# Transformer layer: sliding-window sink attention, gated feed-forward, two layer norms

A Trainium2 kernel in raw Bass, and a series of changes to it. Each change is traced through the code, then its result is given.

The kernel runs one post-norm layer on 512 tokens of width 2048, with every large matmul split into float32r high and low parts that are summed in PSUM. Five engine streams are ordered by hand through counting semaphores: sync loads weights into three `raw` slots, the scalar engine makes the high parts and exponentials, the vector engine makes the low parts, maxima and sums, gpsimd prepares constants, biases and the scaled residual, and the tensor engine multiplies. Attention loops over four key/value heads, interleaving query projection, scores, probability transposes and value products, then adds each head's output rows into `acc`. Banks 0 to 7 of `ps` are reused by all of these, so a bank may be written again only after a count shows that its readers are done. A second loop over feed-forward groups follows the same scheme, and layer normalisation closes each half.

## The inputs

The reference program's inputs, by name, type and shape:

~~~text
x: float32 [1, 512, 2048]
a_w_in: float32 [1, 2048, 2560]
a_sinks: float32 [1, 32]
a_w_out: float32 [1, 2048, 2048]
b_w_in: float32 [0, 2048, 7680]
b_w_out: float32 [0, 2048, 2048]
c_w_in: float32 [0, 2048, 3664]
c_w_out: float32 [0, 2048, 2048]
ln_g: float32 [1, 2, 2048]
ln_b: float32 [1, 2, 2048]
ffn_w_gate_up: float32 [1, 2048, 11264]
ffn_w_down: float32 [1, 5632, 2048]
~~~

## The kernel

This version passes the check below.

~~~python
from contextlib import ExitStack
import concourse.bass as bass
from concourse import mybir
F32 = mybir.dt.float32
F32R = mybir.dt.float32r
I32 = mybir.dt.int32
ALU = mybir.AluOpType
ACT = mybir.ActivationFunctionType
P = 128
LN_EPS = 1e-5
DEPTH = 1
ALPHA = (2 * DEPTH) ** 0.25
HEAD_DIM = 64
N_HEADS = 32
GQA = 8
WINDOW = 128
MASKED = 1.0e30
def trunk_layer(nc, x, w_in, sinks, w_out, ln_g, ln_b, w_gu, w_dn, out):
    S, D = x.shape[1], x.shape[2]
    Q_DIM = N_HEADS * HEAD_DIM
    KV_DIM = (w_in.shape[2] - Q_DIM) // 2
    FF = w_dn.shape[1]
    TT = S // P
    KD = D // P
    NN = D // 512
    KVH = N_HEADS // GQA
    TPJ = GQA // 2
    GC = 4
    NG = FF // P // GC
    HS = 1024
    A_UNITS = TPJ + 1 + NN
    B_UNITS = 2 * GC + NN
    assert S == 512 and D == 2048 and FF % (P * GC) == 0 and A_UNITS == 9 and B_UNITS == 12
    SCALE = HEAD_DIM ** -0.5
    SLOPE = [2.0 ** (-8.0 * (r + 1) / N_HEADS) for r in range(GQA)]
    SLOPE_STEP = 2.0 ** (-8.0 * GQA / N_HEADS)
    x_rows = x.rearrange("o (t p) d -> (o p) t d", p=P)
    out_rows = out.rearrange("o (t p) d -> (o p) t d", p=P)
    win_v = w_in.rearrange("o (k p) m -> (o p) k m", p=P)
    wout_v = w_out.rearrange("o (k p) m -> (o p) k m", p=P)
    wgu_v = w_gu.rearrange("o (k p) m -> (o p) k m", p=P)
    wdn_v = w_dn.rearrange("o (k p) m -> (o p) k m", p=P)
    with ExitStack() as ctx:
        def sb(name, shape, dt=F32):
            return ctx.enter_context(nc.sbuf_tensor(name, shape, dt))
        def sem(name):
            return ctx.enter_context(nc.semaphore(name))
        xt_hi = sb("xt_hi", [P, KD, S], F32R)
        xt_lo = sb("xt_lo", [P, KD, S], F32R)
        acc = sb("acc", [P, TT, D])
        raw = sb("raw", [P, 3, 2 * HS])
        w_hi = sb("w_hi", [P, 3, HS], F32R)
        w_lo = sb("w_lo", [P, 3, HS], F32R)
        ht_hi = sb("ht_hi", [P, 4, S], F32R)
        ht_lo = sb("ht_lo", [P, 4, S], F32R)
        ident = sb("ident", [P, P])
        eps = sb("eps", [P, 1])
        stats = sb("stats", [P, TT, NN * 6])
        meanvar = sb("meanvar", [P, TT, 2])
        std = sb("std", [P, TT])
        rstd = sb("rstd", [P, TT])
        with ExitStack() as a_ctx:
            def sa(name, shape, dt=F32):
                return a_ctx.enter_context(nc.sbuf_tensor(name, shape, dt))
            k_hi = sa("k_hi", [P, S], F32R)
            k_lo = sa("k_lo", [P, S], F32R)
            v_hi = sa("v_hi", [P, TT, 192], F32R)
            v_lo = sa("v_lo", [P, TT, 192], F32R)
            vt = sa("vt", [HEAD_DIM, S])
            q_st = sa("q_st", [P, 2, S], F32R)
            bias = sa("bias", [P, 2, 2, 256])
            prob = sa("prob", [P, 2, 2, 896])
            pt_hi = sa("pt_hi", [P, 2, 512], F32R)
            pt_lo = sa("pt_lo", [P, 2, 512], F32R)
            dist = sa("dist", [P, 256])
            dist_i = sa("dist_i", [P, 256], I32)
            sink_all = sa("sink_all", [P, N_HEADS])
            sink_j = sa("sink_j", [P, GQA])
            rmax = sa("rmax", [P, 2, 2, TT])
            negm = sa("negm", [P, 2, 2, TT])
            esink = sa("esink", [P, 2, 2, TT])
            rsum = sa("rsum", [P, 2, 2, TT])
            den = sa("den", [P, 2, 2, TT])
            rden = sa("rden", [P, 2, 2, TT])
        with ExitStack() as b_ctx:
            def sb2(name, shape, dt=F32):
                return b_ctx.enter_context(nc.sbuf_tensor(name, shape, dt))
            lng = sb2("lng", [P, D])
            lnb = sb2("lnb", [P, D])
            sg = sb2("sg", [P, S])
            hm = sb2("hm", [P, S])
        ps = ctx.enter_context(nc.psum_tensor("ps", [P, 8, 512], F32))
        SCORE_BANK = (4, 5)
        PT_BANK, PV_BANK = 6, 7
        A_BANKS = ([1, 2, 3, 0], [4, 5, 7, 6])
        A_BANKS_LAST = ([0, 1, 2, 3], [4, 5, 7, 6])
        B_BANKS = ([0, 1, 2, 3], [4, 5, 6, 7])
        x_in = [sem(f"x_in{t}") for t in range(TT)]
        raw_in = [sem(f"raw_in{s}") for s in range(3)]
        rawv_in = sem("rawv_in")
        sinks_in = sem("sinks_in")
        ln1_in = sem("ln1_in")
        ln2_in = sem("ln2_in")
        out_sent = sem("out_sent")
        consts = sem("consts")
        hi_made = sem("hi_made")
        lo_made = sem("lo_made")
        w_used = sem("w_used")
        xt_tr = sem("xt_tr")
        xt_hi_made = sem("xt_hi_made")
        xt_lo_made = sem("xt_lo_made")
        q_hi_made = sem("q_hi_made")
        q_lo_made = sem("q_lo_made")
        kv_hi_made = sem("kv_hi_made")
        k_lo_made = sem("k_lo_made")
        v_tr = sem("v_tr")
        v_hi_made = sem("v_hi_made")
        v_lo_made = sem("v_lo_made")
        sink_set = sem("sink_set")
        bias_set = sem("bias_set")
        dist_set = sem("dist_set")
        s_done = sem("s_done")
        s_read = sem("s_read")
        negm_made = sem("negm_made")
        exp_made = sem("exp_made")
        den_made = sem("den_made")
        rden_made = sem("rden_made")
        p_made = sem("p_made")
        pt_tr = sem("pt_tr")
        pt_hi_made = sem("pt_hi_made")
        pt_lo_made = sem("pt_lo_made")
        pv_done = sem("pv_done")
        o_hi_made = sem("o_hi_made")
        o_lo_made = sem("o_lo_made")
        a_sum = sem("a_sum")
        a_added = sem("a_added")
        b_sum = sem("b_sum")
        b_added = sem("b_added")
        stat_made = sem("stat_made")
        mean_made = sem("mean_made")
        std_made = sem("std_made")
        rstd_made = sem("rstd_made")
        centered = sem("centered")
        ln_made = sem("ln_made")
        sg_made = sem("sg_made")
        hm_made = sem("hm_made")
        h_hi_made = sem("h_hi_made")
        h_lo_made = sem("h_lo_made")
        waited_dve = sem("waited_dve")
        waited_pool = sem("waited_pool")
        waited_pe = sem("waited_pe")
        block = ctx.enter_context(nc.Block())
        def halves(third, off):
            return 6 * third + 2 * off
        def half_slot(off, h):
            return (2 * off + h) % 3
        def block_cols(b):
            return max(256 * b - 128, 0), 256 * b
        @block.sync
        def _(sp):
            def load(third, off, src, wait=True):
                if wait:
                    sp.wait_ge(lo_made, halves(third, off) - 4)
                n = src.shape[2]
                dst = raw[:, off % 3, :].rearrange("p (k n) -> p k n", n=n)
                sp.dma_start(dst, src).then_inc(raw_in[off % 3], 16)
            def load_q(third, off, j, i):
                load(third, off, win_v[:, :, bass.ds(512 * j + P * i, P)], wait=not first_units(third, off))
            def first_units(third, off):
                return isinstance(third, int) and 3 * third + off < 3
            def load_kv(third, off, j):
                if not first_units(third, off):
                    sp.wait_ge(lo_made, halves(third, off) - 4)
                dst = raw[:, off % 3, :].rearrange("p (k n) -> p k n", n=P)
                sp.dma_start(dst[:, :, 0:64], win_v[:, :, bass.ds(Q_DIM + 64 * j, 64)]).then_inc(raw_in[off % 3], 16)
                sp.dma_start(dst[:, :, 64:128], win_v[:, :, bass.ds(Q_DIM + KV_DIM + 64 * j, 64)])\
                  .then_inc(rawv_in, 16)
            def load_wout(third, off, j, n):
                load(third, off, wout_v[:, bass.ds(4 * j, 4), n * 512:(n + 1) * 512])
            for t in range(2):
                sp.dma_start(acc[:, t, :], x_rows[:, t, :]).then_inc(x_in[t], 16)
            load_kv(0, 0, 0)
            for t in range(2, TT):
                sp.dma_start(acc[:, t, :], x_rows[:, t, :]).then_inc(x_in[t], 16)
            load_q(0, 1, 0, 0)
            load_q(0, 2, 0, 1)
            with sp.Fori(0, KVH - 1) as j:
                third = 3 * j
                load_q(third, 3, j, 2)
                load_q(third, 4, j, 3)
                load_kv(third, 5, j + 1)
                for n in range(NN):
                    load_wout(third, 6 + n, j, n)
                load_q(third, 10, j, 4)
                load_q(third, 11, j, 5)
            j, third = KVH - 1, 3 * (KVH - 1)
            load_q(third, 3, j, 2)
            load_q(third, 4, j, 3)
            for n in range(NN):
                load_wout(third, 5 + n, j, n)
            sp.wait_ge(o_lo_made, TPJ * KVH)
            sp.dma_start(lng[:, :], ln_g[0, 0, :].partition_broadcast(P)).then_inc(ln1_in, 16)
            sp.dma_start(lnb[:, :], ln_b[0, 0, :].partition_broadcast(P)).then_inc(ln1_in, 16)
            with sp.Fori(0, NG) as g:
                third = 4 * g + 12
                for c in range(GC):
                    load(third, 2 * c, wgu_v[:, :, bass.ds(512 * g + P * c, P)])
                    load(third, 2 * c + 1, wgu_v[:, :, bass.ds(FF + 512 * g + P * c, P)])
                for n in range(NN):
                    load(third, 2 * GC + n, wdn_v[:, bass.ds(4 * g, 4), n * 512:(n + 1) * 512])
            sp.wait_ge(ln_made, TT)
            sp.dma_start(lng[:, :], ln_g[0, 1, :].partition_broadcast(P)).then_inc(ln2_in, 16)
            sp.dma_start(lnb[:, :], ln_b[0, 1, :].partition_broadcast(P)).then_inc(ln2_in, 16)
            for t in range(TT):
                sp.wait_ge(ln_made, TT + t + 1)
                sp.dma_start(out_rows[:, t, :], acc[:, t, :]).then_inc(out_sent, 16)
            sp.wait_ge(out_sent, 16 * TT)
        @block.gpsimd
        def _(pool):
            nc.gpsimd.memset(ident[:, :], 0.0).then_inc(consts, 1)
            pool.wait_ge(consts, 1)
            nc.gpsimd.affine_select(out=ident[:, :], in_=ident[:, :], compare_op=ALU.not_equal, fill=1.0,
                                    base=0, pattern=[[-1, P]], channel_multiplier=1).then_inc(consts, 1)
            nc.gpsimd.memset(eps[:, :], LN_EPS).then_inc(consts, 1)
            nc.gpsimd.memset(v_hi[:, :, :].bitcast(F32), 0.0).then_inc(consts, 1)
            nc.gpsimd.memset(v_lo[:, :, :].bitcast(F32), 0.0).then_inc(consts, 1)
            nc.gpsimd.iota(dist_i[:, :], pattern=[[-1, 256]], base=P, channel_multiplier=1).then_inc(consts, 1)
            pool.wait_ge(consts, 6)
            nc.gpsimd.tensor_copy(dist[:, :], dist_i[:, :]).then_inc(consts, 1)
            pool.wait_ge(consts, 7)
            nc.gpsimd.affine_select(out=dist[:, :], in_=dist[:, :], compare_op=ALU.is_ge, fill=MASKED,
                                    base=P, pattern=[[-1, 256]], channel_multiplier=1).then_inc(consts, 1)
            pool.wait_ge(consts, 8)
            nc.gpsimd.affine_select(out=dist[:, :], in_=dist[:, :], compare_op=ALU.is_ge, fill=MASKED,
                                    base=WINDOW - 1 - P, pattern=[[1, 256]], channel_multiplier=-1).then_inc(consts, 1)
            pool.wait_ge(consts, 9)
            pool.wait_ge(sinks_in, 16)
            def kv_head(j, last):
                pool.wait_ge(exp_made, GQA * j)
                nc.gpsimd.tensor_copy(sink_j[:, :], sink_all[:, bass.ds(GQA * j, GQA)]).then_inc(sink_set, 1)
                for i in range(TPJ):
                    if i >= 2:
                        pool.wait_ge(s_read, 16 * j + 4 * (i - 1))
                    pool.sem_inc(waited_pool, 1)
                    for h in range(2):
                        step = nc.gpsimd.tensor_scalar(bias[:, i % 2, h, :], dist[:, :], -SLOPE[2 * i + h], None, ALU.mult)
                    step.then_inc(bias_set, 1)
                if not last:
                    pool.wait_ge(bias_set, TPJ * j + TPJ)
                    pool.sem_inc(waited_pool, 1)
                    nc.gpsimd.tensor_scalar(dist[:, :], dist[:, :], SLOPE_STEP, None, ALU.mult).then_inc(dist_set, 1)
                    pool.wait_ge(dist_set, j + 1)
            def scale_residual(phase, added):
                for t in range(TT):
                    pool.wait_ge(xt_tr, 16 * phase + 4 * t + 4)
                    nc.gpsimd.tensor_scalar(acc[:, t, :], acc[:, t, :], ALPHA, None, ALU.mult).then_inc(added, 1)
            scale_residual(0, a_added)
            with pool.Fori(0, KVH - 1) as j:
                kv_head(j, False)
            kv_head(KVH - 1, True)
            scale_residual(1, b_added)
        @block.scalar
        def _(act):
            def split_hi(third, off, h, first=False, kv=None):
                if h == 0:
                    act.wait_ge(raw_in[off % 3], 16 * (third + off // 3 + 1))
                    if kv is not None:
                        act.wait_ge(rawv_in, 16 * (kv + 1))
                if not first:
                    act.wait_ge(w_used, halves(third, off) + h - 2)
                nc.scalar.activation(w_hi[:, half_slot(off, h), :], raw[:, off % 3, h * HS:(h + 1) * HS],
                                     ACT.Copy).then_inc(hi_made, 1)
            def xt_evac(phase):
                for e in range(16):
                    t, q = divmod(e, 4)
                    act.wait_ge(xt_tr, 16 * phase + e + 1)
                    nc.scalar.activation(xt_hi[:, 4 * q:4 * q + 4, t * P:(t + 1) * P],
                                         ps[:, e % 8, :].rearrange("p (k n) -> p k n", n=P),
                                         ACT.Copy).then_inc(xt_hi_made, 1)
            def kv_evac(third, off, m):
                act.wait_ge(w_used, halves(third, off) + 2)
                nc.scalar.activation(k_hi[0:64, :], ps[0:64, 0, :], ACT.Copy)
                nc.scalar.activation(k_hi[64:128, :], ps[0:64, 0, :], ACT.Copy)
                nc.scalar.activation(vt[:, :], ps[64:128, 0, :], ACT.Copy).then_inc(kv_hi_made, 1)
            def v_evac(m):
                act.wait_ge(v_tr, m + 1)
                nc.scalar.activation(v_hi[:, :, 64:128], ps[:, PT_BANK, 0:256].rearrange("p (c d) -> p c d", d=64),
                                     ACT.Copy).then_inc(v_hi_made, 1)
            def q_evac(third, off, i):
                act.wait_ge(w_used, halves(third, off) + 2)
                nc.scalar.activation(q_st[0:64, 0, :], ps[0:64, i, :], ACT.Copy, scale=SCALE).then_inc(q_hi_made, 1)
                nc.scalar.activation(q_st[64:128, 1, :], ps[64:128, i, :], ACT.Copy, scale=SCALE).then_inc(q_hi_made, 1)
            def exps(a, i, h):
                act.wait_ge(negm_made, 2 * a + h + 1)
                nc.scalar.activation(esink[:, i % 2, h, :], negm[:, i % 2, h, :], ACT.Exp,
                                     bias=sink_j[:, 2 * i + h:2 * i + h + 1])
                for b in range(TT):
                    c0, own = block_cols(b)
                    c1 = own + 128
                    step = nc.scalar.activation(prob[:, i % 2, h, c0:c1], prob[:, i % 2, h, c0:c1], ACT.Exp,
                                                bias=negm[:, i % 2, h, b:b + 1],
                                                accum_out=rsum[:, i % 2, h, b:b + 1])
                step.then_inc(exp_made, 1)
            def pt_evac(b, y):
                n = 384 if y % 2 else 512
                if y >= 2:
                    act.wait_ge(pv_done, 4 * b + y - 1)
                act.wait_ge(pt_tr, 4 * b + y + 1)
                nc.scalar.activation(pt_hi[:, y % 2, 0:n], ps[:, PT_BANK, 0:n], ACT.Copy).then_inc(pt_hi_made, 1)
            def o_evac(b, i):
                act.wait_ge(pv_done, 4 * b + 4)
                nc.scalar.activation(ht_hi[:, i, :], ps[:, PV_BANK, :], ACT.Copy).then_inc(o_hi_made, 1)
            def attention(j, third, last):
                a = 4 * j
                split_hi(third, 2, 0)
                split_hi(third, 2, 1)
                for i in range(1, 4 if last else 5):
                    kv = j + 1 if (i == 3 and not last) else None
                    q_evac(third, i, i - 1)
                    if i >= 3:
                        o_evac(a + i - 3, i - 3)
                    split_hi(third, i + 2, 0, kv=kv)
                    if i >= 2:
                        pt_evac(a + i - 2, 0)
                    exps(a + i - 1, i - 1, 0)
                    if i >= 2:
                        pt_evac(a + i - 2, 1)
                    split_hi(third, i + 2, 1)
                    if i >= 2:
                        pt_evac(a + i - 2, 2)
                    exps(a + i - 1, i - 1, 1)
                    if i >= 2:
                        pt_evac(a + i - 2, 3)
                if last:
                    q_evac(third, 4, 3)
                    o_evac(a + 1, 1)
                    split_hi(third, 6, 0)
                    pt_evac(a + 2, 0)
                    exps(a + 3, 3, 0)
                    for y in (1, 2, 3):
                        pt_evac(a + 2, y)
                    o_evac(a + 2, 2)
                    exps(a + 3, 3, 1)
                    split_hi(third, 6, 1)
                    for y in range(4):
                        pt_evac(a + 3, y)
                    o_evac(a + 3, 3)
                else:
                    kv_evac(third, 5, j + 1)
                    o_evac(a + 2, 2)
                    pt_evac(a + 3, 0)
                    split_hi(third, 7, 0)
                    pt_evac(a + 3, 1)
                    pt_evac(a + 3, 2)
                    split_hi(third, 7, 1)
                    pt_evac(a + 3, 3)
                    o_evac(a + 3, 3)
                    v_evac(j + 1)
                first_row = 5 if last else 6
                for n in range(1, NN):
                    for h in range(2):
                        split_hi(third, first_row + n + 1, h)
            def layer_norm_std(which):
                for t in range(TT):
                    act.wait_ge(mean_made, TT * which + t + 1)
                    nc.scalar.activation(std[:, t:t + 1], meanvar[:, t, 1:2], ACT.Sqrt,
                                         bias=eps[:, :]).then_inc(std_made, 1)
            def ffn_group(g, third, last):
                for c in range(GC):
                    for h in range(2):
                        split_hi(third, 2 * c + 1, h)
                    act.wait_ge(w_used, halves(third, 2 * c) + 2)
                    nc.scalar.activation(sg[:, :], ps[:, 2 * c, :], ACT.Silu).then_inc(sg_made, 1)
                    for h in range(2):
                        split_hi(third, 2 * c + 2, h)
                    act.wait_ge(hm_made, 4 * g + c + 1)
                    nc.scalar.activation(ht_hi[:, c, :], hm[:, :], ACT.Copy).then_inc(h_hi_made, 1)
                for n in range(NN - 1 if last else NN):
                    for h in range(2):
                        split_hi(third, 2 * GC + n + 1, h)
            act.dma_start(sink_all[:, :], sinks[0, :].partition_broadcast(P)).then_inc(sinks_in, 16)
            xt_evac(0)
            split_hi(0, 0, 0, first=True, kv=0)
            split_hi(0, 0, 1, first=True)
            split_hi(0, 1, 0)
            split_hi(0, 1, 1)
            kv_evac(0, 0, 0)
            act.wait_ge(consts, 5)
            v_evac(0)
            with act.Fori(0, KVH - 1) as j:
                attention(j, 3 * j, False)
            attention(KVH - 1, 3 * (KVH - 1), True)
            layer_norm_std(0)
            xt_evac(1)
            with act.Fori(0, NG - 1) as g:
                ffn_group(g, 4 * g + 12, False)
            ffn_group(NG - 1, 4 * (NG - 1) + 12, True)
            layer_norm_std(1)
        @block.vector
        def _(dve):
            def split_lo(third, off, h):
                dve.wait_ge(hi_made, halves(third, off) + h + 1)
                nc.vector.tensor_tensor(w_lo[:, half_slot(off, h), :], raw[:, off % 3, h * HS:(h + 1) * HS],
                                        w_hi[:, half_slot(off, h), :].bitcast(F32), ALU.subtract).then_inc(lo_made, 1)
            def xt_evac(phase):
                for e in range(16):
                    t, q = divmod(e, 4)
                    dve.wait_ge(xt_hi_made, 16 * phase + e + 1)
                    nc.vector.tensor_tensor(xt_lo[:, 4 * q:4 * q + 4, t * P:(t + 1) * P],
                                            ps[:, e % 8, :].rearrange("p (k n) -> p k n", n=P),
                                            xt_hi[:, 4 * q:4 * q + 4, t * P:(t + 1) * P].bitcast(F32),
                                            ALU.subtract).then_inc(xt_lo_made, 1)
            def kv_evac(m):
                dve.wait_ge(kv_hi_made, m + 1)
                nc.vector.tensor_tensor(k_lo[0:64, :], ps[0:64, 0, :], k_hi[0:64, :].bitcast(F32), ALU.subtract)
                nc.vector.tensor_tensor(k_lo[64:128, :], ps[0:64, 0, :], k_hi[0:64, :].bitcast(F32),
                                        ALU.subtract).then_inc(k_lo_made, 1)
            def v_evac(m):
                dve.wait_ge(v_hi_made, m + 1)
                nc.vector.tensor_tensor(v_lo[:, :, 64:128], ps[:, PT_BANK, 0:256].rearrange("p (c d) -> p c d", d=64),
                                        v_hi[:, :, 64:128].bitcast(F32), ALU.subtract).then_inc(v_lo_made, 1)
            def q_evac(a, i):
                for h in range(2):
                    top = slice(64 * h, 64 * h + 64)
                    other = slice(64 - 64 * h, 128 - 64 * h)
                    dve.wait_ge(q_hi_made, 2 * a + h + 1)
                    nc.vector.scalar_tensor_tensor(out=q_st[other, h, :], in0=ps[top, i, :], scalar=SCALE,
                                                   in1=q_st[top, h, :].bitcast(F32), op0=ALU.mult,
                                                   op1=ALU.subtract).then_inc(q_lo_made, 1)
            def scores(a, i, group):
                h, half = divmod(group, 2)
                if group == 0:
                    dve.wait_ge(bias_set, a + 1)
                dve.wait_ge(s_done, 4 * a + group + 1)
                dve.sem_inc(waited_dve, 1)
                at = 0
                for b in (2 * half, 2 * half + 1):
                    n = 128 if b == 0 else 256
                    c0 = block_cols(b)[0]
                    step = nc.vector.tensor_tensor_reduce(
                        out=prob[:, i % 2, h, c0:c0 + n], in0=ps[:, SCORE_BANK[group % 2], at:at + n],
                        in1=bias[:, i % 2, h, 256 - n:256], scale=1.0, scalar=-3.0e38, op0=ALU.add, op1=ALU.max,
                        accum_out=rmax[:, i % 2, h, b:b + 1])
                    at += n
                step.then_inc(s_read, 1)
            def neg_max(j, i, h):
                if h == 0 and i == 0:
                    dve.wait_ge(sink_set, j + 1)
                dve.wait_ge(s_read, 16 * j + 4 * i + 2 * h + 2)
                nc.vector.tensor_scalar(negm[:, i % 2, h, :], rmax[:, i % 2, h, :], sink_j[:, 2 * i + h:2 * i + h + 1],
                                        -1.0, ALU.max, ALU.mult).then_inc(negm_made, 1)
            def normalise(a, i, h):
                hd = 2 * a + h + 1
                dve.wait_ge(exp_made, hd)
                nc.vector.tensor_tensor(den[:, i % 2, h, :], rsum[:, i % 2, h, :], esink[:, i % 2, h, :],
                                        ALU.add).then_inc(den_made, 1)
                dve.wait_ge(den_made, hd)
                nc.vector.reciprocal(rden[:, i % 2, h, :], den[:, i % 2, h, :]).then_inc(rden_made, 1)
                dve.wait_ge(rden_made, hd)
                for b in range(TT):
                    c0 = block_cols(b)[0]
                    n = 128 if b == 0 else 256
                    step = nc.vector.tensor_scalar(prob[:, i % 2, h, c0:c0 + n], prob[:, i % 2, h, c0:c0 + n],
                                                   rden[:, i % 2, h, b:b + 1], None, ALU.mult)
                step.then_inc(p_made, 1)
            def pt_evac(b, y):
                n = 384 if y % 2 else 512
                dve.wait_ge(pt_hi_made, 4 * b + y + 1)
                nc.vector.tensor_tensor(pt_lo[:, y % 2, 0:n], ps[:, PT_BANK, 0:n], pt_hi[:, y % 2, 0:n].bitcast(F32),
                                        ALU.subtract).then_inc(pt_lo_made, 1)
            def o_evac(b, i):
                dve.wait_ge(o_hi_made, b + 1)
                nc.vector.tensor_tensor(ht_lo[:, i, :], ps[:, PV_BANK, :], ht_hi[:, i, :].bitcast(F32),
                                        ALU.subtract).then_inc(o_lo_made, 1)
            def add_parts(turn, n, third, off, banks, summed, added, norm):
                base = 16 * turn
                for t in range(TT):
                    if t < TT - 1:
                        dve.wait_ge(summed, 12 * turn + 3 * n + t + 1)
                    else:
                        dve.wait_ge(w_used, halves(third, off) + 2)
                    part = acc[:, t, n * 512:(n + 1) * 512]
                    nc.vector.tensor_tensor(part, part, ps[:, banks[t], :], ALU.add).then_inc(added, 1)
                    if norm:
                        dve.wait_ge(added, 4 + base + 4 * n + t + 1)
                        nc.vector.bn_stats(stats[:, t, 6 * n:6 * n + 6], part).then_inc(stat_made, 1)
            def attention(j, third, last):
                a = 4 * j
                split_lo(third, 2, 0)
                split_lo(third, 2, 1)
                for i in range(1, 4 if last else 5):
                    q_evac(a + i - 1, i - 1)
                    if i >= 3:
                        o_evac(a + i - 3, i - 3)
                    split_lo(third, i + 2, 0)
                    if i >= 2:
                        pt_evac(a + i - 2, 0)
                    scores(a + i - 1, i - 1, 0)
                    scores(a + i - 1, i - 1, 1)
                    neg_max(j, i - 1, 0)
                    if i >= 2:
                        pt_evac(a + i - 2, 1)
                    split_lo(third, i + 2, 1)
                    normalise(a + i - 1, i - 1, 0)
                    scores(a + i - 1, i - 1, 2)
                    if i >= 2:
                        pt_evac(a + i - 2, 2)
                    scores(a + i - 1, i - 1, 3)
                    neg_max(j, i - 1, 1)
                    normalise(a + i - 1, i - 1, 1)
                    if i >= 2:
                        pt_evac(a + i - 2, 3)
                if last:
                    q_evac(a + 3, 3)
                    o_evac(a + 1, 1)
                    split_lo(third, 6, 0)
                    pt_evac(a + 2, 0)
                    scores(a + 3, 3, 0)
                    scores(a + 3, 3, 1)
                    neg_max(j, 3, 0)
                    pt_evac(a + 2, 1)
                    normalise(a + 3, 3, 0)
                    scores(a + 3, 3, 2)
                    pt_evac(a + 2, 2)
                    scores(a + 3, 3, 3)
                    neg_max(j, 3, 1)
                    pt_evac(a + 2, 3)
                    o_evac(a + 2, 2)
                    normalise(a + 3, 3, 1)
                    split_lo(third, 6, 1)
                    for y in range(4):
                        pt_evac(a + 3, y)
                    o_evac(a + 3, 3)
                else:
                    kv_evac(j + 1)
                    o_evac(a + 2, 2)
                    pt_evac(a + 3, 0)
                    split_lo(third, 7, 0)
                    pt_evac(a + 3, 1)
                    pt_evac(a + 3, 2)
                    split_lo(third, 7, 1)
                    pt_evac(a + 3, 3)
                    o_evac(a + 3, 3)
                    v_evac(j + 1)
                dve.wait_ge(a_added, 16 * j + 4)
                first_row = 5 if last else 6
                banks = A_BANKS_LAST if last else A_BANKS
                add_parts(j, 0, third, first_row, banks[0], a_sum, a_added, last)
                for n in range(1, NN):
                    for h in range(2):
                        split_lo(third, first_row + n + 1, h)
                    add_parts(j, n, third, first_row + n, banks[n % 2], a_sum, a_added, last)
            def layer_norm(which, loaded):
                done = TT * which
                for t in range(TT):
                    dve.wait_ge(stat_made, 16 * which + 12 + t + 1)
                    nc.vector.bn_aggr(meanvar[:, t, :], stats[:, t, :]).then_inc(mean_made, 1)
                dve.wait_ge(loaded, 32)
                for t in range(TT):
                    dve.wait_ge(std_made, done + t + 1)
                    nc.vector.reciprocal(rstd[:, t:t + 1], std[:, t:t + 1]).then_inc(rstd_made, 1)
                    dve.wait_ge(mean_made, done + t + 1)
                    nc.vector.scalar_tensor_tensor(out=acc[:, t, :], in0=acc[:, t, :], scalar=meanvar[:, t, 0:1],
                                                   in1=lng[:, :], op0=ALU.subtract, op1=ALU.mult).then_inc(centered, 1)
                    dve.wait_ge(rstd_made, done + t + 1)
                    dve.wait_ge(centered, done + t + 1)
                    nc.vector.scalar_tensor_tensor(out=acc[:, t, :], in0=acc[:, t, :], scalar=rstd[:, t:t + 1],
                                                   in1=lnb[:, :], op0=ALU.mult, op1=ALU.add).then_inc(ln_made, 1)
            def ffn_group(g, third, last):
                for c in range(GC):
                    for u in (2 * c + 1, 2 * c + 2):
                        for h in range(2):
                            split_lo(third, u, h)
                    dve.wait_ge(w_used, halves(third, 2 * c + 1) + 2)
                    dve.wait_ge(sg_made, 4 * g + c + 1)
                    nc.vector.tensor_tensor(hm[:, :], sg[:, :], ps[:, 2 * c + 1, :], ALU.mult).then_inc(hm_made, 1)
                    dve.wait_ge(h_hi_made, 4 * g + c + 1)
                    nc.vector.tensor_tensor(ht_lo[:, c, :], hm[:, :], ht_hi[:, c, :].bitcast(F32),
                                            ALU.subtract).then_inc(h_lo_made, 1)
                dve.wait_ge(b_added, 16 * g + 4)
                for n in range(NN):
                    if not (last and n == NN - 1):
                        for h in range(2):
                            split_lo(third, 2 * GC + n + 1, h)
                    add_parts(g, n, third, 2 * GC + n, B_BANKS[n % 2], b_sum, b_added, last)
            xt_evac(0)
            for off in range(2):
                for h in range(2):
                    split_lo(0, off, h)
            kv_evac(0)
            v_evac(0)
            with dve.Fori(0, KVH - 1) as j:
                attention(j, 3 * j, False)
            attention(KVH - 1, 3 * (KVH - 1), True)
            layer_norm(0, ln1_in)
            xt_evac(1)
            with dve.Fori(0, NG - 1) as g:
                ffn_group(g, 4 * g + 12, False)
            ffn_group(NG - 1, 4 * (NG - 1) + 12, True)
            layer_norm(1, ln2_in)
        @block.tensor
        def _(pe):
            def transpose_rows(phase):
                for e in range(16):
                    t, q = divmod(e, 4)
                    if q == 0:
                        if phase == 0:
                            pe.wait_ge(x_in[t], 16)
                        else:
                            pe.wait_ge(ln_made, t + 1)
                    if e >= 8:
                        pe.wait_ge(xt_lo_made, 16 * phase + e - 7)
                    for k in range(4):
                        kk = 4 * q + k
                        step = nc.tensor.transpose(ps[:, e % 8, k * P:(k + 1) * P],
                                                   acc[:, t, kk * P:(kk + 1) * P], ident[:, :])
                    step.then_inc(xt_tr, 1)
            def column_step(third, off, k, bank):
                h, kk = divmod(k, 8)
                s = half_slot(off, h)
                if kk == 0:
                    pe.wait_ge(lo_made, halves(third, off) + h + 1)
                hi = w_hi[:, s, kk * P:(kk + 1) * P]
                lo = w_lo[:, s, kk * P:(kk + 1) * P]
                nc.tensor.matmul(ps[:, bank, :], hi, xt_lo[:, k, :], start=(k == 0), stop=False)
                nc.tensor.matmul(ps[:, bank, :], hi, xt_hi[:, k, :], start=False, stop=False)
                step = nc.tensor.matmul(ps[:, bank, :], lo, xt_hi[:, k, :], start=False, stop=(k == KD - 1))
                if kk == 7:
                    step.then_inc(w_used, 1)
            def row_step(third, off, kk, t, bank, summed):
                h, half_k = divmod(kk, 2)
                s = half_slot(off, h)
                if half_k == 0 and t == 0:
                    pe.wait_ge(lo_made, halves(third, off) + h + 1)
                hi = w_hi[:, s, half_k * 512:(half_k + 1) * 512]
                lo = w_lo[:, s, half_k * 512:(half_k + 1) * 512]
                tok = slice(t * P, (t + 1) * P)
                nc.tensor.matmul(ps[:, bank, :], ht_hi[:, kk, tok], lo, start=(kk == 0), stop=False)
                nc.tensor.matmul(ps[:, bank, :], ht_hi[:, kk, tok], hi, start=False, stop=False)
                step = nc.tensor.matmul(ps[:, bank, :], ht_lo[:, kk, tok], hi, start=False, stop=(kk == 3))
                if half_k == 1 and t == TT - 1:
                    step.then_inc(w_used, 1)
                elif kk == 3:
                    step.then_inc(summed, 1)
            def scores(a, i, j, group):
                h, half = divmod(group, 2)
                bank = SCORE_BANK[group % 2]
                if i == 0 and group == 0:
                    pe.wait_ge(k_lo_made, j + 1)
                    pe.wait_ge(a_added, 16 * j + 4)
                elif i > 0 or group >= 2:
                    pe.wait_ge(s_read, 4 * a + group - 1)
                if half == 0:
                    pe.wait_ge(q_lo_made, 2 * a + h + 1)
                at = 0
                for b in (2 * half, 2 * half + 1):
                    n = 128 if b == 0 else 256
                    keys = slice((b + 1) * P - n, (b + 1) * P)
                    q = q_st[:, h, b * P:(b + 1) * P]
                    nc.tensor.matmul(ps[:, bank, at:at + n], q, k_lo[:, keys], start=True, stop=False)
                    step = nc.tensor.matmul(ps[:, bank, at:at + n], q, k_hi[:, keys], start=False, stop=True)
                    at += n
                step.then_inc(s_done, 1)
            def transpose_p(b, i, y):
                h, half = divmod(y, 2)
                if half == 0:
                    pe.wait_ge(p_made, 2 * b + h + 1)
                pe.wait_ge(pt_lo_made, 4 * b + y)
                at = 0
                for c in (2 * half, 2 * half + 1):
                    own = block_cols(c)[1]
                    step = nc.tensor.transpose(ps[:, PT_BANK, at:at + P], prob[:, i % 2, h, own:own + P], ident[:, :])
                    at += P
                    if c < TT - 1:
                        prev = block_cols(c + 1)[0]
                        step = nc.tensor.transpose(ps[:, PT_BANK, at:at + P], prob[:, i % 2, h, prev:prev + P],
                                                   ident[:, :])
                        at += P
                step.then_inc(pt_tr, 1)
            def p_times_v(b, i, j, y):
                h, half = divmod(y, 2)
                if y == 0:
                    if i == 0:
                        pe.wait_ge(v_lo_made, j + 1)
                    pe.wait_ge(o_lo_made, b)
                pe.wait_ge(pt_lo_made, 4 * b + y + 1)
                cols = slice(64, 192) if h == 0 else slice(0, 128)
                at = 0
                for c in (2 * half, 2 * half + 1):
                    n = 256 if c < TT - 1 else 128
                    o = ps[:, PV_BANK, c * P:c * P + n]
                    vh, vl = v_hi[:, c, cols], v_lo[:, c, cols]
                    ph, pl = pt_hi[:, y % 2, at:at + n], pt_lo[:, y % 2, at:at + n]
                    nc.tensor.matmul(o, vl, ph, start=(y == 0 and c == 0), stop=False, skip_group_check=True)
                    nc.tensor.matmul(o, vh, pl, start=False, stop=False, skip_group_check=True)
                    step = nc.tensor.matmul(o, vh, ph, start=False, stop=(y == 3 and c == TT - 1), skip_group_check=True)
                    at += n
                step.then_inc(pv_done, 1)
            def transpose_v(m, groups):
                pe.wait_ge(kv_hi_made, m + 1)
                if groups is not None:
                    pe.wait_ge(pt_lo_made, groups)
                pe.sem_inc(waited_pe, 1)
                for c in range(TT):
                    step = nc.tensor.transpose(ps[:, PT_BANK, 64 * c:64 * c + 64], vt[:, c * P:(c + 1) * P],
                                               ident[0:64, 0:64])
                step.then_inc(v_tr, 1)
            def attention(j, third, last):
                a = 4 * j
                pe.wait_ge(a_added, 16 * j)
                for k in range(KD):
                    column_step(third, 1, k, 0)
                for i in range(1, 4 if last else 5):
                    bank = i % 4
                    for k in range(KD):
                        column_step(third, 1 + i, k, bank)
                        if k == 3:
                            scores(a + i - 1, i - 1, j, 0)
                        if k == 4:
                            scores(a + i - 1, i - 1, j, 1)
                        if k == 8:
                            scores(a + i - 1, i - 1, j, 2)
                        if k == 9:
                            scores(a + i - 1, i - 1, j, 3)
                        if i >= 2:
                            if k == 1:
                                transpose_p(a + i - 2, i - 2, 0)
                            if k == 5:
                                p_times_v(a + i - 2, i - 2, j, 0)
                                transpose_p(a + i - 2, i - 2, 1)
                            if k == 9:
                                p_times_v(a + i - 2, i - 2, j, 1)
                                transpose_p(a + i - 2, i - 2, 2)
                            if k == 12:
                                p_times_v(a + i - 2, i - 2, j, 2)
                                transpose_p(a + i - 2, i - 2, 3)
                            if k == 15:
                                p_times_v(a + i - 2, i - 2, j, 3)
                if last:
                    row_units_last(j, third, a)
                else:
                    row_units(j, third, a)
            PART_0 = [(0, 0), (0, 1), (0, 2), (1, 0), (1, 1), (1, 2), (0, 3), (1, 3)]
            PART_0 += [(kk, t) for kk in (2, 3) for t in range(TT)]
            def row_units(j, third, a):
                for s, (kk, t) in enumerate(PART_0):
                    if (kk, t) == (0, 0):
                        pe.wait_ge(o_lo_made, 4 * j + 2)
                    if (kk, t) == (2, 0):
                        pe.wait_ge(o_lo_made, 4 * j + 3)
                    if (kk, t) == (0, 3):
                        pe.wait_ge(k_lo_made, j + 2)
                    if (kk, t) == (3, 0):
                        pe.wait_ge(o_lo_made, 4 * j + 4)
                    row_step(third, 6, kk, t, A_BANKS[0][t], a_sum)
                    if s == 0:
                        transpose_p(a + 3, 3, 0)
                    if s in (3, 6, 9):
                        p_times_v(a + 3, 3, j, s // 3 - 1)
                        transpose_p(a + 3, 3, s // 3)
                    if s == 11:
                        p_times_v(a + 3, 3, j, 3)
                    if s == 12:
                        transpose_v(j + 1, 16 * j + 16)
                pe.wait_ge(v_lo_made, j + 2)
                other_row_units(j, third, 6, A_BANKS)
            def row_units_last(j, third, a):
                for s, (kk, t) in enumerate(PART_0):
                    if t == 0:
                        pe.wait_ge(o_lo_made, 4 * j + kk + 1)
                    if (kk, t) == (0, 3):
                        pe.wait_ge(q_lo_made, 8 * j + 8)
                    row_step(third, 5, kk, t, A_BANKS_LAST[0][t], a_sum)
                    if s == 1:
                        transpose_p(a + 2, 2, 0)
                    if s == 3:
                        scores(a + 3, 3, j, 0)
                    if s == 4:
                        scores(a + 3, 3, j, 1)
                    if s == 5:
                        p_times_v(a + 2, 2, j, 0)
                        transpose_p(a + 2, 2, 1)
                    if s == 6:
                        scores(a + 3, 3, j, 2)
                    if s == 7:
                        p_times_v(a + 2, 2, j, 1)
                        transpose_p(a + 2, 2, 2)
                        scores(a + 3, 3, j, 3)
                        p_times_v(a + 2, 2, j, 2)
                        transpose_p(a + 2, 2, 3)
                        p_times_v(a + 2, 2, j, 3)
                    if s == 11:
                        transpose_p(a + 3, 3, 0)
                        for y in range(3):
                            p_times_v(a + 3, 3, j, y)
                            transpose_p(a + 3, 3, y + 1)
                        p_times_v(a + 3, 3, j, 3)
                other_row_units(j, third, 5, A_BANKS_LAST)
            def other_row_units(j, third, first, banks):
                for n in range(1, NN):
                    for kk in range(4):
                        for t in range(TT):
                            if kk == 0 and n >= 2:
                                pe.wait_ge(a_added, 16 * j + 4 + 4 * (n - 2) + t + 1)
                            row_step(third, first + n, kk, t, banks[n % 2][t], a_sum)
            def ffn_group(g, third):
                for c in range(GC):
                    for up in range(2):
                        if up == 0 and c == 0:
                            pe.wait_ge(b_added, 16 * g)
                        if up == 0 and c == 2:
                            pe.wait_ge(b_added, 16 * g + 4)
                        for k in range(KD):
                            column_step(third, 2 * c + up, k, 2 * c + up)
                for n in range(NN):
                    for kk in range(4):
                        if n == 0:
                            pe.wait_ge(h_lo_made, 4 * g + max(kk + 1, 2))
                        for t in range(TT):
                            if kk == 0 and n >= 2:
                                pe.wait_ge(b_added, 16 * g + 4 + 4 * (n - 2) + t + 1)
                            row_step(third, 2 * GC + n, kk, t, B_BANKS[n % 2][t], b_sum)
            pe.wait_ge(consts, 2)
            transpose_rows(0)
            pe.wait_ge(xt_lo_made, 16)
            for k in range(KD):
                column_step(0, 0, k, 0)
            transpose_v(0, None)
            pe.wait_ge(k_lo_made, 1)
            pe.wait_ge(v_lo_made, 1)
            with pe.Fori(0, KVH - 1) as j:
                attention(j, 3 * j, False)
            attention(KVH - 1, 3 * (KVH - 1), True)
            transpose_rows(1)
            pe.wait_ge(xt_lo_made, 32)
            with pe.Fori(0, NG) as g:
                ffn_group(g, 4 * g + 12)
_INS = ["x", "a_w_in", "a_sinks", "a_w_out", "ln_g", "ln_b", "ffn_w_gate_up", "ffn_w_down"]
def kernel(**inputs):
    import numpy as _np
    import concourse.bacc as _bacc
    from concourse import mybir as _mybir
    from concourse.bass_utils import run_bass_kernel_spmd as _run
    nc = _bacc.Bacc("TRN2", target_bir_lowering=False, num_devices=1)
    arrays, args = {}, []
    for name in _INS:
        a = _np.ascontiguousarray(inputs[name])
        arrays[f"in_{name}"] = a
        args.append(nc.dram_tensor(f"in_{name}", a.shape, _mybir.dt.from_np(a.dtype), kind="ExternalInput").ap())
    shape = inputs["x"].shape
    result = nc.dram_tensor("out_rows", shape, _mybir.dt.float32, kind="ExternalOutput").ap()
    trunk_layer(nc, *args, result)
    r = _run(nc, [arrays], core_ids=[0])
    return r.results[0]["out_rows"]
~~~

## The check

Each version is built for the chip and then run in the instruction-level simulator with its race detector on. The run must end, and the outputs must be finite and agree with the reference within bounds. A version can fail by a data race (a PSUM bank conflict among them), a semaphore race, a deadlock, NaN or inf, wrong values, a read of memory that it has not written, or a refusal by the build. The simulator fills memory that was never written with NaN and refuses most reads of bytes that still belong to an earlier tile.

## Change 1, to the kernel above

~~~diff
--- before.py
+++ after.py
@@ -236,7 +236,8 @@
             pool.wait_ge(consts, 9)
             pool.wait_ge(sinks_in, 16)
             def kv_head(j, last):
-                pool.wait_ge(exp_made, GQA * j)
+                pool.wait_ge(a_added, 16 * j + 1)
+                pool.sem_inc(waited_pool, 1)
                 nc.gpsimd.tensor_copy(sink_j[:, :], sink_all[:, bass.ds(GQA * j, GQA)]).then_inc(sink_set, 1)
                 for i in range(TPJ):
                     if i >= 2:
@@ -707,7 +708,7 @@
                 step.then_inc(v_tr, 1)
             def attention(j, third, last):
                 a = 4 * j
-                pe.wait_ge(a_added, 16 * j)
+                pe.wait_ge(a_added, 16 * j + 1)
                 for k in range(KD):
                     column_step(third, 1, k, 0)
                 for i in range(1, 4 if last else 5):
@@ -807,7 +808,7 @@
                 for c in range(GC):
                     for up in range(2):
                         if up == 0 and c == 0:
-                            pe.wait_ge(b_added, 16 * g)
+                            pe.wait_ge(b_added, 16 * g + 1)
                         if up == 0 and c == 2:
                             pe.wait_ge(b_added, 16 * g + 4)
                         for k in range(KD):
~~~

The change makes `kv_head` wait on `a_added` instead of `exp_made`, with an added `waited_pool` increment, and raises one `a_added` and one `b_added` wait on the tensor engine by one. Two things are to be checked: whether all reads of `sink_j` and `bias` from the previous head precede their rewriting, and whether the new counts are reached, with the banks written next already drained, on every pass.

`add_parts` adds 16 counts per head to the 4 of `scale_residual`, so for j ≥ 1 `a_added` reaches `16 * j + 1` with head j-1's add of `n` 3, `t` 0. The vector engine issues it after its last `normalise`, which waited for `exp_made` 8j. Each `exps` waited for `negm_made`, and the last `neg_max` waited for `s_read` 16j. So every read of `sink_j`, and every read of either `bias` slot by `scores`, is finished before gpsimd rewrites them. `waited_pool` is waited on nowhere.

The add needs `a_sum` 12(j-1) + 10, incremented by a matmul that stands ahead of the tensor engine's wait, so the count arrives. Bank 0, written next, last held `n` 2, whose four adds end at count 16j, one lower.

The feed-forward count follows the same arithmetic: `n` 2 of group g-1 empties banks 0 to 3 at `b_added` 16g, and `n` 3, `t` 0 gives 16g + 1. In the first pass of each loop the value needed is 1, from `scale_residual`.

Verdict: it passes the check.

Result: the version passed the check.

## Change 2, to the kernel above

~~~diff
--- before.py
+++ after.py
@@ -385,7 +385,6 @@
             split_hi(0, 1, 0)
             split_hi(0, 1, 1)
             kv_evac(0, 0, 0)
-            act.wait_ge(consts, 5)
             v_evac(0)
             with act.Fori(0, KVH - 1) as j:
                 attention(j, 3 * j, False)
~~~

The change removes the scalar engine's wait for `consts` to reach 5 before `v_evac(0)`. Two things are to be checked: whether the gpsimd memset of `v_hi` is ordered before the scalar engine's write of `v_hi[:, :, 64:128]`, and whether the gpsimd memset of `v_lo` is ordered before the vector engine's write of `v_lo[:, :, 64:128]`.

Gpsimd raises `consts` once per setup instruction: `ident` memset 1, `affine_select` 2, `eps` 3, `v_hi` memset 4, `v_lo` memset 5. The scalar engine's write into `v_hi[:, :, 64:128]` in `v_evac(0)` now waits only for `act.wait_ge(v_tr, m + 1)`. That count comes from `transpose_v(0, None)` on the tensor engine, whose sole wait on gpsimd so far is `pe.wait_ge(consts, 2)`. Its other waits, `x_in`, `xt_lo_made`, `lo_made` and `kv_hi_made`, come from loads and from the scalar and vector engines, none of which has waited on gpsimd.

The scalar write is thus ordered behind the first two gpsimd instructions, and the memset of `v_hi` is the fourth. The memset may land after the write and zero the first head's values.

`v_lo` has the same gap: the vector engine's write waits only for `v_hi_made`, so it inherited its order from the removed line. It is met second, because `v_hi_made` is raised by the scalar write that is already unordered.

Verdict: it fails with a data race.

Result: the version failed with a data race.

~~~text
RaceCondition: Single-core race (core 0)
WRITE(v_hi) without proper synchronization with prior op WRITE(v_hi) which is Pool instruction #9, but this WRITE is only synchronized with Pool instructions through #7.
Prior Instruction I-298 :  PL Memset out=[dt.float32@v_hi_set:[[768, 128], [1, 768]]] mode=Const constant=0  update:S[consts]++1
Current Instruction I-439 : ACT Activation wait:S[v_tr]>=1 out=[dt.float32r@v_hi_set+64:[[768, 128], [192, 4], [1, 64]]] in=[dt.float32@ps_set+3072:[[4096, 128], [1, 256]], 0, 1, 0] func=ActivationFunctionType.Copy  update:S[v_hi_made]++1
~~~

## Change 3, to the kernel above

This one passes the check and is taken as given; a later change starts from it.

~~~diff
--- before.py
+++ after.py
@@ -241,13 +241,11 @@
                 for i in range(TPJ):
                     if i >= 2:
                         pool.wait_ge(s_read, 16 * j + 4 * (i - 1))
-                    pool.sem_inc(waited_pool, 1)
                     for h in range(2):
                         step = nc.gpsimd.tensor_scalar(bias[:, i % 2, h, :], dist[:, :], -SLOPE[2 * i + h], None, ALU.mult)
                     step.then_inc(bias_set, 1)
                 if not last:
                     pool.wait_ge(bias_set, TPJ * j + TPJ)
-                    pool.sem_inc(waited_pool, 1)
                     nc.gpsimd.tensor_scalar(dist[:, :], dist[:, :], SLOPE_STEP, None, ALU.mult).then_inc(dist_set, 1)
                     pool.wait_ge(dist_set, j + 1)
             def scale_residual(phase, added):
~~~

## Change 4, to the kernel above

~~~diff
--- before.py
+++ after.py
@@ -93,7 +93,6 @@
         SCORE_BANK = (4, 5)
         PT_BANK, PV_BANK = 6, 7
         A_BANKS = ([1, 2, 3, 0], [4, 5, 7, 6])
-        A_BANKS_LAST = ([0, 1, 2, 3], [4, 5, 7, 6])
         B_BANKS = ([0, 1, 2, 3], [4, 5, 6, 7])
         x_in = [sem(f"x_in{t}") for t in range(TT)]
         raw_in = [sem(f"raw_in{s}") for s in range(3)]
@@ -544,12 +543,11 @@
                     v_evac(j + 1)
                 dve.wait_ge(a_added, 16 * j + 4)
                 first_row = 5 if last else 6
-                banks = A_BANKS_LAST if last else A_BANKS
-                add_parts(j, 0, third, first_row, banks[0], a_sum, a_added, last)
+                add_parts(j, 0, third, first_row, A_BANKS[0], a_sum, a_added, last)
                 for n in range(1, NN):
                     for h in range(2):
                         split_lo(third, first_row + n + 1, h)
-                    add_parts(j, n, third, first_row + n, banks[n % 2], a_sum, a_added, last)
+                    add_parts(j, n, third, first_row + n, A_BANKS[n % 2], a_sum, a_added, last)
             def layer_norm(which, loaded):
                 done = TT * which
                 for t in range(TT):
@@ -740,10 +738,10 @@
                     row_units_last(j, third, a)
                 else:
                     row_units(j, third, a)
-            PART_0 = [(0, 0), (0, 1), (0, 2), (1, 0), (1, 1), (1, 2), (0, 3), (1, 3)]
-            PART_0 += [(kk, t) for kk in (2, 3) for t in range(TT)]
             def row_units(j, third, a):
-                for s, (kk, t) in enumerate(PART_0):
+                order = [(0, 0), (0, 1), (0, 2), (1, 0), (1, 1), (1, 2), (0, 3), (1, 3)]
+                order += [(kk, t) for kk in (2, 3) for t in range(TT)]
+                for s, (kk, t) in enumerate(order):
                     if (kk, t) == (0, 0):
                         pe.wait_ge(o_lo_made, 4 * j + 2)
                     if (kk, t) == (2, 0):
@@ -763,14 +761,15 @@
                     if s == 12:
                         transpose_v(j + 1, 16 * j + 16)
                 pe.wait_ge(v_lo_made, j + 2)
-                other_row_units(j, third, 6, A_BANKS)
+                other_row_units(j, third, 6)
             def row_units_last(j, third, a):
-                for s, (kk, t) in enumerate(PART_0):
-                    if t == 0:
+                for s in range(16):
+                    kk, t = divmod(s, TT)
+                    if s == 0:
+                        pe.wait_ge(o_lo_made, 4 * j + 1)
+                    if t == 0 and kk:
                         pe.wait_ge(o_lo_made, 4 * j + kk + 1)
-                    if (kk, t) == (0, 3):
-                        pe.wait_ge(q_lo_made, 8 * j + 8)
-                    row_step(third, 5, kk, t, A_BANKS_LAST[0][t], a_sum)
+                    row_step(third, 5, kk, t, A_BANKS[0][t], a_sum)
                     if s == 1:
                         transpose_p(a + 2, 2, 0)
                     if s == 3:
@@ -795,14 +794,14 @@
                             p_times_v(a + 3, 3, j, y)
                             transpose_p(a + 3, 3, y + 1)
                         p_times_v(a + 3, 3, j, 3)
-                other_row_units(j, third, 5, A_BANKS_LAST)
-            def other_row_units(j, third, first, banks):
+                other_row_units(j, third, 5)
+            def other_row_units(j, third, first):
                 for n in range(1, NN):
                     for kk in range(4):
                         for t in range(TT):
                             if kk == 0 and n >= 2:
                                 pe.wait_ge(a_added, 16 * j + 4 + 4 * (n - 2) + t + 1)
-                            row_step(third, first + n, kk, t, banks[n % 2][t], a_sum)
+                            row_step(third, first + n, kk, t, A_BANKS[n % 2][t], a_sum)
             def ffn_group(g, third):
                 for c in range(GC):
                     for up in range(2):
~~~

The change drops `A_BANKS_LAST`, so the last head uses `A_BANKS`, and `row_units_last` runs its steps in plain `kk`, `t` order without the `q_lo_made` wait. Two things are to be checked: whether bank 3 has been read by both `q_evac` functions before `row_step` overwrites it, and whether `add_parts` reads, for each `t`, the bank that `row_step` completed.

In the last head `column_step` leaves the query pair of `i` 3 in bank 3. The scalar engine reads it in `q_evac(third, 4, 3)`, after the `i` 3 pass that ends with `pt_evac(a + i - 2, 3)`; the vector engine's `q_evac(a + 3, 3)` reads it afterwards. `row_units_last` now takes `A_BANKS[0]`, so step `s` 2 (`kk` 0, `t` 2) writes bank 3 with `start=(kk == 0)`.

Before that step the tensor engine has waited for `o_lo_made` 4j + 1, for `lo_made` of unit 5's first half, and, in `transpose_p(a + 2, 2, 0)`, for `p_made` and `pt_lo_made` 4(a + 2). The furthest of these reaches `pt_evac(a + 1, 3)`, the scalar work just ahead of `q_evac(third, 4, 3)`. The first `q_lo_made` wait for this pair is in `scores(a + 3, 3, j, 0)`, after `s` 3. The write and the scalar read of bank 3 are unordered, a collision by the Trainium skill's page "PSUM — Partial Sum Buffer", and the query can be overwritten unread.

`add_parts` and `row_step` index the same `A_BANKS` list, so the second place holds.

Verdict: it fails with a data race.

Result: the version failed with a data race.

~~~text
PsumBankConflict: PSUM bank conflict (core 0): PE WRITE(ps) and the earlier Activation READ(ps) both use PSUM bank 3, partitions 0-31, and nothing orders them: the earlier instruction is Activation instruction #349 and engine PE is only synchronized with Activation instructions through #348. Two engines may not access one 2048-byte PSUM bank within the same 32-partition quadrant at the same time, reads included and whether or not their bytes overlap (here partitions 0-63 on Activation and 0-127 on PE): the bank is one single-ported RAM per partition and the hardware does not arbitrate. On trn2 the NEFF runs to completion and NRT reports TRAINIUM_NC_ERROR_TYPE_PSUM_COLLISION (NRT_EXEC_COMPLETED_WITH_ERR, code 1004), a colliding read can return corrupted data and a colliding Activation or DVE write is mostly dropped; measured for every pairing of a PE write, an Activation read or write and a DVE read or write in one block, clean across quadrants and across banks. Order the two with a semaphore wait, or put them on different banks. (neuron-cc's scheduler fences such pairs, in a pass concourse does not run; Tile serializes the accesses to each PSUM bank.)
[cut]
~~~

## Change 5, on top of change 3

~~~diff
--- before.py
+++ after.py
@@ -93,7 +93,6 @@
         SCORE_BANK = (4, 5)
         PT_BANK, PV_BANK = 6, 7
         A_BANKS = ([1, 2, 3, 0], [4, 5, 7, 6])
-        A_BANKS_LAST = ([0, 1, 2, 3], [4, 5, 7, 6])
         B_BANKS = ([0, 1, 2, 3], [4, 5, 6, 7])
         x_in = [sem(f"x_in{t}") for t in range(TT)]
         raw_in = [sem(f"raw_in{s}") for s in range(3)]
@@ -146,9 +145,6 @@
         hm_made = sem("hm_made")
         h_hi_made = sem("h_hi_made")
         h_lo_made = sem("h_lo_made")
-        waited_dve = sem("waited_dve")
-        waited_pool = sem("waited_pool")
-        waited_pe = sem("waited_pe")
         block = ctx.enter_context(nc.Block())
         def halves(third, off):
             return 6 * third + 2 * off
@@ -383,7 +379,6 @@
             split_hi(0, 1, 0)
             split_hi(0, 1, 1)
             kv_evac(0, 0, 0)
-            act.wait_ge(consts, 5)
             v_evac(0)
             with act.Fori(0, KVH - 1) as j:
                 attention(j, 3 * j, False)
@@ -430,7 +425,6 @@
                 if group == 0:
                     dve.wait_ge(bias_set, a + 1)
                 dve.wait_ge(s_done, 4 * a + group + 1)
-                dve.sem_inc(waited_dve, 1)
                 at = 0
                 for b in (2 * half, 2 * half + 1):
                     n = 128 if b == 0 else 256
@@ -542,12 +536,11 @@
                     v_evac(j + 1)
                 dve.wait_ge(a_added, 16 * j + 4)
                 first_row = 5 if last else 6
-                banks = A_BANKS_LAST if last else A_BANKS
-                add_parts(j, 0, third, first_row, banks[0], a_sum, a_added, last)
+                add_parts(j, 0, third, first_row, A_BANKS[0], a_sum, a_added, last)
                 for n in range(1, NN):
                     for h in range(2):
                         split_lo(third, first_row + n + 1, h)
-                    add_parts(j, n, third, first_row + n, banks[n % 2], a_sum, a_added, last)
+                    add_parts(j, n, third, first_row + n, A_BANKS[n % 2], a_sum, a_added, last)
             def layer_norm(which, loaded):
                 done = TT * which
                 for t in range(TT):
@@ -586,6 +579,7 @@
                 for h in range(2):
                     split_lo(0, off, h)
             kv_evac(0)
+            dve.wait_ge(consts, 5)
             v_evac(0)
             with dve.Fori(0, KVH - 1) as j:
                 attention(j, 3 * j, False)
@@ -698,7 +692,6 @@
                 pe.wait_ge(kv_hi_made, m + 1)
                 if groups is not None:
                     pe.wait_ge(pt_lo_made, groups)
-                pe.sem_inc(waited_pe, 1)
                 for c in range(TT):
                     step = nc.tensor.transpose(ps[:, PT_BANK, 64 * c:64 * c + 64], vt[:, c * P:(c + 1) * P],
                                                ident[0:64, 0:64])
@@ -738,10 +731,10 @@
                     row_units_last(j, third, a)
                 else:
                     row_units(j, third, a)
-            PART_0 = [(0, 0), (0, 1), (0, 2), (1, 0), (1, 1), (1, 2), (0, 3), (1, 3)]
-            PART_0 += [(kk, t) for kk in (2, 3) for t in range(TT)]
             def row_units(j, third, a):
-                for s, (kk, t) in enumerate(PART_0):
+                order = [(0, 0), (0, 1), (0, 2), (1, 0), (1, 1), (1, 2), (0, 3), (1, 3)]
+                order += [(kk, t) for kk in (2, 3) for t in range(TT)]
+                for s, (kk, t) in enumerate(order):
                     if (kk, t) == (0, 0):
                         pe.wait_ge(o_lo_made, 4 * j + 2)
                     if (kk, t) == (2, 0):
@@ -761,14 +754,15 @@
                     if s == 12:
                         transpose_v(j + 1, 16 * j + 16)
                 pe.wait_ge(v_lo_made, j + 2)
-                other_row_units(j, third, 6, A_BANKS)
+                other_row_units(j, third, 6)
             def row_units_last(j, third, a):
-                for s, (kk, t) in enumerate(PART_0):
-                    if t == 0:
+                for s in range(16):
+                    kk, t = divmod(s, TT)
+                    if s == 0:
+                        pe.wait_ge(o_lo_made, 4 * j + 1)
+                    if t == 0 and kk:
                         pe.wait_ge(o_lo_made, 4 * j + kk + 1)
-                    if (kk, t) == (0, 3):
-                        pe.wait_ge(q_lo_made, 8 * j + 8)
-                    row_step(third, 5, kk, t, A_BANKS_LAST[0][t], a_sum)
+                    row_step(third, 5, kk, t, A_BANKS[0][t], a_sum)
                     if s == 1:
                         transpose_p(a + 2, 2, 0)
                     if s == 3:
@@ -793,14 +787,14 @@
                             p_times_v(a + 3, 3, j, y)
                             transpose_p(a + 3, 3, y + 1)
                         p_times_v(a + 3, 3, j, 3)
-                other_row_units(j, third, 5, A_BANKS_LAST)
-            def other_row_units(j, third, first, banks):
+                other_row_units(j, third, 5)
+            def other_row_units(j, third, first):
                 for n in range(1, NN):
                     for kk in range(4):
                         for t in range(TT):
                             if kk == 0 and n >= 2:
                                 pe.wait_ge(a_added, 16 * j + 4 + 4 * (n - 2) + t + 1)
-                            row_step(third, first + n, kk, t, banks[n % 2][t], a_sum)
+                            row_step(third, first + n, kk, t, A_BANKS[n % 2][t], a_sum)
             def ffn_group(g, third):
                 for c in range(GC):
                     for up in range(2):
~~~

The change drops the remaining `waited_*` semaphores, moves the `consts` wait for the first `v_evac` from the scalar to the vector engine, and gives the last head `A_BANKS` with plain step order. Two things are to be checked: whether the memset of `v_hi` precedes the scalar engine's write into it, and whether bank 3 is read by both `q_evac` functions before `row_units_last` overwrites it.

The memset of `v_hi` is gpsimd's fourth increment of `consts`. With `act.wait_ge(consts, 5)` gone, the scalar engine's `v_evac(0)` waits only for `v_tr` 1, raised by `transpose_v(0, None)`. The tensor engine had waited for `consts` 2, which covers the `ident` memset and its `affine_select`, and for nothing later from gpsimd. The new `dve.wait_ge(consts, 5)` holds only the vector queue: it orders the `v_lo` write, while the scalar write to `v_hi` precedes the vector engine's `v_evac(0)` through `v_hi_made`. The memset and that scalar write are unordered, and the zeros may land on top of the values.

Bank 3 is a second fault. In the last head step `s` 2 writes it through `A_BANKS[0][2]`, while the furthest wait, `pt_lo_made` 4(a + 2), reaches only `pt_evac(a + 1, 3)`, just ahead of the scalar `q_evac(third, 4, 3)` that reads the bank. `v_evac(0)` runs before the head loop, so the `v_hi` race is met first. The `waited_*` semaphores were never waited on.

Verdict: it fails with a data race.

Result: the version failed with a data race.

~~~text
RaceCondition: Single-core race (core 0)
WRITE(v_hi) without proper synchronization with prior op WRITE(v_hi) which is Pool instruction #9, but this WRITE is only synchronized with Pool instructions through #7.
Prior Instruction I-298 :  PL Memset out=[dt.float32@v_hi_set:[[768, 128], [1, 768]]] mode=Const constant=0  update:S[consts]++1
Current Instruction I-430 : ACT Activation wait:S[v_tr]>=1 out=[dt.float32r@v_hi_set+64:[[768, 128], [192, 4], [1, 64]]] in=[dt.float32@ps_set+3072:[[4096, 128], [1, 256]], 0, 1, 0] func=ActivationFunctionType.Copy  update:S[v_hi_made]++1
~~~
